# A change to a kernel

A Trainium2 kernel in raw Bass. Each change is traced through the code before it is run; then its result is given, and at the end why.

## The inputs

From the reference program:

~~~python
D_MODEL = 1024
BATCH = 1
SEQ = 512
DEPTH = 2
CHUNK = 64
N_MIXERS = 2
N_MLSTM = (DEPTH + 1) // 2
N_RGLRU = DEPTH // 2
ML_HEADS = 8
ML_QK_DIM = D_MODEL // 2 // ML_HEADS
ML_V_DIM = D_MODEL // ML_HEADS
ML_QK = ML_HEADS * ML_QK_DIM
ML_V = ML_HEADS * ML_V_DIM
ML_IN = 2 * ML_QK + 2 * ML_V + 2 * ML_HEADS
GATE_CAP = 15.0
ML_M_INIT = -1e30
LRU_WIDTH = D_MODEL
LRU_BLOCKS = 4
LRU_BLOCK = LRU_WIDTH // LRU_BLOCKS
CONV_WIDTH = 4
LRU_C = 8.0
_FF_RAW = -(-8 * D_MODEL // 3)
D_FF = -(-_FF_RAW // 256) * 256
EPS = 1e-6
kernel_name = "hybrid_mlstm_rglru_trunk"
~~~

The reference program's inputs, by name, type and shape:

~~~text
x: float32 [1, 512, 1024]
ml_w_in: float32 [1, 1024, 3088]
ml_b_if: float32 [1, 16]
ml_head_norm: float32 [1, 1024]
ml_w_out: float32 [1, 1024, 1024]
lru_w_in: float32 [1, 1024, 2048]
lru_conv_w: float32 [1, 4, 1024]
lru_conv_b: float32 [1, 1024]
lru_w_gate_a: float32 [1, 4, 256, 256]
lru_b_gate_a: float32 [1, 1024]
lru_w_gate_x: float32 [1, 4, 256, 256]
lru_b_gate_x: float32 [1, 1024]
lru_lambda: float32 [1, 1024]
lru_w_out: float32 [1, 1024, 1024]
norm_pre_mix: float32 [2, 1024]
norm_post_mix: float32 [2, 1024]
norm_pre_ffn: float32 [2, 1024]
norm_post_ffn: float32 [2, 1024]
ffn_w_gate: float32 [2, 1024, 2816]
ffn_w_up: float32 [2, 1024, 2816]
ffn_w_down: float32 [2, 2816, 1024]
~~~

## The kernel

This version passes the check below. Parts that the changes do not touch are left out, as marked.

~~~python
from contextlib import ExitStack
import numpy as np
import concourse.bass as bass
import concourse.mybir as mybir
F32 = mybir.dt.float32
F32R = mybir.dt.float32r
ALU = mybir.AluOpType
ACT = mybir.ActivationFunctionType
P = 128
D = 1024
S = 512
KT = D // P
TT = S // P
HALF = S // 2
# ... lines 15 to 21 left out
CONV = 4
FF = 2816
FT = FF // P
# ... lines 25 to 33 left out
N_U = N_DOWN0 + 2 * KT
# ... lines 35 to 41 left out
V_PREMIX, V_POSTMIX, V_PREFFN, V_POSTFFN, V_HEAD, V_CONVW, V_CONVB, V_LAM, V_BA = (
# ... lines 43 to 47 left out
def build(nc, a, out):
    ctx = ExitStack()
    with ctx:
# ... lines 51 to 56 left out
        vt = sb("vt", [P, P])
        vx = sb("vx", [P, KT])
        ident = sb("ident", [P, P])
        ones = sb("ones", [P, P])
# ... lines 61 to 73 left out
        accy = sb("accy", [P, S])
        hsq = sb("hsq", [P, KT, HALF])
        diag = sb("diag", [P, 2, P])
        sil = sb("sil", [P, 2, S])
        prod = sb("prod", [P, 2, S])
        region = free[0]
        acth = sb("acth", [P, FT, S], F32R)
        actl = sb("actl", [P, FT, S], F32R)
# ... lines 82 to 113 left out
        upad = sb("upad", [P, KT, CONV - 1 + S + 1])
# ... lines 115 to 120 left out
        lamc = sb("lamc", [P, 6, KT])
# ... lines 122 to 127 left out
        bank = [ctx.enter_context(nc.psum_tensor(f"bank{i}", [P, 512], F32))[:, :] for i in range(8)]
        M = bank[:4]
        SUM = bank[4:6]
        ROW = bank[6:8]
        def sem(name):
            return ctx.enter_context(nc.semaphore(name))
# ... lines 134 to 152 left out
        ysum = sem("ysum")
        ymean = sem("ymean")
        yroot = sem("yroot")
        ydiag = sem("ydiag")
        yrow = sem("yrow")
# ... lines 158 to 163 stand in the diff
        hdiag = sem("hdiag")
        hrow = sem("hrow")
        xf = sem("xf")
        xh = sem("xh")
        xl_v = sem("xl_v")
        xl = sem("xl")
        row_in = sem("row_in")
        gate_in = sem("gate_in")
        up_in = sem("up_in")
# ... lines 173 to 175 left out
        silu = sem("silu")
        prod_done = sem("prod_done")
        act_h = sem("act_h")
        act_l = sem("act_l")
# ... lines 180 to 207 left out
        upz = sem("upz")
# ... lines 209 to 225 left out
        lam_a = sem("lam_a")
        lam_v = sem("lam_v")
# ... lines 228 to 245 left out
        def item_ready(bd, i):
            n, base = first_block[bd], done_before[bd]
# ... lines 248 to 269 left out
        def gate_ready(layer, b, j, m):
            nu = (N_UP0, N_UP1)[layer]
# ... lines 272 to 278 left out
        def _(sp):
            def load(n, src, c=BC, slot=None, wait=None, landed=None):
                s = n % 2 if slot is None else slot
                if wait is None:
                    wait = n - 1 if n >= 2 else None
                if wait is not None:
# ... lines 285 to 313 left out
            def ffn(layer, nu, nd):
                wg, wu = rows(a["ffn_w_gate"][layer]), rows(a["ffn_w_up"][layer])
                wd = rows(a["ffn_w_down"][layer])
                with sp.Fori(0, FP) as j:
                    load(0, wg[:, :, bass.ds(j * BC, BC)], slot=0, wait=nu + 2 * j - 1)
                    load(1, wu[:, :, bass.ds(j * BC, BC)], slot=1, wait=nu + 2 * j)
                with sp.Fori(0, KT) as m:
                    load(0, wd[:, 0:DKT, bass.ds(m * P, P)], c=P, slot=0, wait=nd + 2 * m - 1)
                    load(1, wd[:, DKT:FT, bass.ds(m * P, P)], c=P, slot=1, wait=nd + 2 * m)
            ffn(0, N_UP0, N_DOWN0)
            for n in range(4):
                load(N_U + n, w_lru[:, :, D + n * BC:D + (n + 1) * BC])
# ... lines 326 to 340 left out
        def _(act):
            def hi(n, c=2048, slot=None, landed=None, used=None):
                s = n % 2 if slot is None else slot
                act.wait_ge(raw_in[s], 16 * (n // 2 + 1) if landed is None else landed)
                if used is None:
                    used = n - 1 if n >= 2 else None
                if used is not None:
                    act.wait_ge(w_used, used)
                act.activation(wh[s][:, 0:c], raw[s][:, 0:c], ACT.Copy).then_inc(hi_done, 1)
            def item(bd, i, bk, m0, nm, t0, nt, acc):
                act.wait_ge(*item_ready(bd, i))
                src = bank[bk][:, 0:nm * nt].rearrange("p (m t) -> p m t", m=nm)
                sq = sqy[:, 0:nm * nt].rearrange("p (m t) -> p m t", m=nm)
                act.activation(y[:, m0, t0:t0 + nt] if nm == 1 else y[:, m0:m0 + nm, t0:t0 + nt],
                               bank[bk][:, 0:nt] if nm == 1 else src, ACT.Copy)
                act.wait_ge(item_acc, acc)
                act.activation(sqy[:, 0:nt] if nm == 1 else sq,
                               bank[bk][:, 0:nt] if nm == 1 else src, ACT.Square).then_inc(item_out, 1)
            def items(bd, which, lst):
# ... lines 360 to 376 stand in the diff
                    act.activation(xsh[:, k, q * HALF:(q + 1) * HALF], y[:, k, q * HALF:(q + 1) * HALF],
                                   ACT.Copy).then_inc(xh, 1)
            def ffn(layer, nu, nd):
# ... lines 380 to 395 stand in the diff
                        hi(0, c, slot=0, landed=16 * ((nd + 2) // 2 + 1 + t) + 32 * i, used=nd + 1 + 2 * t + 4 * i)
                        hi(1, c, slot=1, landed=16 * ((nd + 2) // 2 + 1 + t) + 32 * i, used=nd + 2 + 2 * t + 4 * i)
                        down_item(bd, i, t)
                hi(nd + 14, c)
                hi(nd + 15, c)
# ... lines 401 to 403 left out
                act.activation(y[:, bass.ds(2 * i + t, 1), :].rearrange("p a t -> p (a t)"), bank[t][:, :], ACT.Copy)
                act.wait_ge(item_acc, accs_before[bd] + 1 + 2 * i + t)
                act.activation(sqy[:, :], bank[t][:, :], ACT.Square).then_inc(item_out, 1)
            def boundary(bd, lst, n, g):
# ... lines 408 to 414 stand in the diff
            for j in range(TT):
                act.wait_ge(x_in[j], 16)
                act.activation(y[:, 2 * j:2 * j + 2, :], xin[:, j, :].rearrange("p (a t) -> p a t", a=2),
                               ACT.Square, accum_out=small[:, 16 + j:17 + j]).then_inc(xsum, 1)
            hi(0)
# ... lines 420 to 423 left out
            hi(1)
            xs_hi(0, 1)
            hi(2)
            act.wait_ge(gates_mm, 1)
            act.wait_ge(g_v, 1)
            act.activation(tg[:, :], SUM[0][0:40, :], ACT.Tanh, bias=bif[0:40, 1:2], scale=1.0 / GATE_CAP).then_inc(g_a, 1)
            act.wait_ge(g_a, 1)
            act.activation(ge[0:8, :], tg[32:40, :], ACT.Exp, scale=-GATE_CAP).then_inc(g_a, 1)
            hi(3)
            act.wait_ge(g_v, 2)
            act.activation(gl_[0:8, :], gy[0:8, :], ACT.Ln).then_inc(g_a, 1)
            act.wait_ge(g_a, 3)
            act.activation(gi[0:8, :], gl_[0:8, :], ACT.Exp, scale=-1.0).then_inc(g_a, 1)
            hi(4)
            act.wait_ge(g_v, 5)
            act.activation(gem[0:8, :], gm[0:8, :], ACT.Exp, scale=-2.0).then_inc(g_a, 1)
            for n in range(5, 10):
                hi(n)
            OFF = [0, 512, 1024, 896]
            def decays(t):
# ... lines 444 to 446 left out
                for i in range(TT):
                    act.activation(dec[:, OFF[i]:OFF[i] + P], masked[t % 2][:, i, :], ACT.Exp,
                                   bias=ct[:, i, t:t + 1])
                for i in range(TT - 1):
                    last = act.activation(dec[:, OFF[i] + P:OFF[i] + S - P * i],
                                          SUM[0][:, (i + 1) * P:S], ACT.Exp, bias=ct[:, i, t:t + 1])
                last.then_inc(decs, 1)
            def square_nums(t):
# ... lines 455 to 457 left out
                for j in range(TT):
                    src = ROW[j // 2][:, (j % 2) * (DV + 1):(j % 2) * (DV + 1) + DV]
                    last = act.activation(hsq[:, j, 0:DV], src, ACT.Square, scale=float(DV) ** -0.5,
                                          accum_out=den[:, t % 2, 0, j:j + 1])
                last.then_inc(nsq, 1)
            def out_gate(t):
                act.wait_ge(*in_ready(16 + t))
                act.activation(sigo[:, t, :], SUM[1], ACT.Sigmoid).then_inc(in_a, 1)
# ... lines 466 to 469 left out
            for t in range(HEADS):
# ... lines 471 to 473 left out
                if t in (2, 4, 6):
                    hi(9 + t // 2)
                out_gate(t)
            square_nums(HEADS - 1)
            for t in range(HEADS):
                mix_hi(t)
                if t == HEADS - 3:
                    hi(13)
            items(0, [0, 1], ITEMS_OUT)
            hi(14)
            items(0, [2, 3], ITEMS_OUT)
            hi(15)
            boundary(0, ITEMS_OUT, N_UP0, V_PREFFN)
            ffn(0, N_UP0, N_DOWN0)
            boundary(1, ITEMS_DOWN, N_U, V_PREMIX + KT)
            CW3 = V_CONVW + 3 * KT
            def last_tap(k0, nk, t0, nt, i):
                act.wait_ge(u_out, i + 1)
                for m in range(nk):
                    k = k0 + m
                    last = act.activation(uc[:, k, t0:t0 + nt], upad[:, k, CONV - 1 + t0:CONV - 1 + t0 + nt],
                                          ACT.Identity, scale=vt[:, CW3 + k:CW3 + k + 1],
                                          bias=vt[:, V_CONVB + k:V_CONVB + k + 1])
                last.then_inc(uc_out, 1)
# ... lines 498 to 513 stand in the diff
                last_tap(k, 1, 0, S, k)
            hi(N_GB0)
            for k in (6, 7):
                last_tap(k, 1, 0, S, k)
            hi(N_GA)
# ... lines 519 to 525 left out
            hi(N_GX)
            for m in range(KT):
                act.wait_ge(*ga_ready(m, 0))
                act.activation(y[:, m, :], bank[2 + m % 2][:, :], ACT.Sigmoid,
                               bias=vt[:, V_BA + m:V_BA + m + 1]).then_inc(ga_out, 1)
            hi(N_GB1)
# ... lines 532 to 537 left out
            hi(N_GB1 + 1)
            act.wait_ge(lam_v, 3)
            act.wait_ge(w_used, N_GX + 1)
            act.wait_ge(ga_out, 2 * KT)
            for m in range(KT):
                act.activation(la[:, m, :], y[:, m, :], ACT.Exp, scale=lamc[:, 4, m:m + 1])
                act.activation(lt[:, m, :], y[:, m, :], ACT.Tanh, scale=lamc[:, 5, m:m + 1]).then_inc(ab, 1)
# ... lines 545 to 547 left out
            for g in range(1, 4):
                gelu(g)
                if g == 1:
                    hi(N_GB1 + 2)
                if g == 2:
                    hi(N_RGOUT)
# ... lines 554 to 556 left out
            hi(N_RGOUT + 1)
            items(2, [0, 1], ITEMS_OUT)
            hi(N_RGOUT + 2)
            items(2, [2, 3], ITEMS_OUT)
            hi(N_RGOUT + 3)
# ... lines 562 to 568 left out
        def _(pool):
# ... lines 570 to 574 left out
            def hsqr(p, q):
                root(small[:, 12 + 2 * q:14 + 2 * q], small[:, 8 + 2 * q:10 + 2 * q], 2, hmean, 2 * p + q + 1, hroot)
            def residual(bd, q):
                for k in range(KT):
                    pool.wait_ge(yscaled, 16 * bd + 8 * q + k + 1)
                    t = slice(q * HALF, (q + 1) * HALF)
                    pool.tensor_tensor(h[:, k, t], h[:, k, t], y[:, k, t], ALU.add).then_inc(h_up, 1)
# ... lines 582 to 586 left out
            def xs_lo(p, q):
                for k in range(1, KT, 2):
                    pool.wait_ge(xh, 16 * p + 8 * q + k + 1)
                    t = slice(q * HALF, (q + 1) * HALF)
                    pool.tensor_tensor(xsl[:, k, t], y[:, k, t], xsh[:, k, t].bitcast(F32),
                                       ALU.subtract).then_inc(xl_p, 1)
            def boundary(bd):
# ... lines 594 to 601 stand in the diff
            pool.memset(ident[:, :], 0.0).then_inc(consts, 1)
            pool.memset(ones[:, :], 1.0).then_inc(consts, 1)
            pool.memset(expo[:, :], -0.5).then_inc(consts, 1)
            pool.memset(mask[:, :], 0.0).then_inc(consts, 1)
            pool.memset(sel[:, :, :], 0.0).then_inc(consts, 1)
            pool.memset(v[:, :, :, DV:DV + 1], 1.0).then_inc(consts, 1)
            pool.wait_ge(consts, 6)
            pool.affine_select(out=ident[:, :], in_=ident[:, :], compare_op=ALU.not_equal, fill=1.0, base=0,
                               pattern=[[-1, P]], channel_multiplier=1).then_inc(consts, 1)
            pool.affine_select(out=mask[:, :], in_=mask[:, :], compare_op=ALU.is_ge, fill=NEG, base=0,
                               pattern=[[1, P]], channel_multiplier=-1).then_inc(consts, 1)
            pool.affine_select(out=sel[:, :, :], in_=sel[:, :, :], compare_op=ALU.not_equal, fill=1.0, base=0,
# ... lines 614 to 640 left out
            residual(3, 0)
            ysq(3, 1)
            residual(3, 1)
        @block.vector
        def _(dve):
            def lo(n, c=2048, slot=None, count=None):
                s = n % 2 if slot is None else slot
                dve.wait_ge(hi_done, n + 1 if count is None else count)
                dve.tensor_tensor(wl[s][:, 0:c], raw[s][:, 0:c], wh[s][:, 0:c].bitcast(F32),
                                  ALU.subtract).then_inc(lo_done, 1)
# ... lines 651 to 654 left out
            def mean(dst, src, done):
                dve.tensor_scalar(dst, src, 1.0 / D, EPS, ALU.mult, ALU.add).then_inc(done, 1)
            def to_diag(col, wait, at, done, free, free_at, diag=diag):
                dve.wait_ge(wait, at)
                if free is not None:
# ... lines 660 to 668 stand in the diff
                dve.wait_ge(item_out, items_before[bd] + i + 1)
                for m in range(nm):
                    dve.wait_ge(item_acc, accs_before[bd] + 1 + acc_ops(lst[:i]) + m)
                    dve.tensor_tensor(accy[:, t0:t0 + nt], accy[:, t0:t0 + nt], sqy[:, m * nt:(m + 1) * nt],
                                      ALU.add).then_inc(item_acc, 1)
            def ymeans(bd, q):
                dve.wait_ge(ysum, 2 * bd + q + 1)
                mean(small[:, 2 * q:2 * q + 2], SUM[q][:, 0:2], ymean)
            def scale_y(bd, q, g):
                dve.wait_ge(yrow, 2 * bd + q + 1)
                t = slice(q * HALF, (q + 1) * HALF)
                for k in range(KT):
                    dve.scalar_tensor_tensor(out=y[:, k, t], in0=y[:, k, t], scalar=vt[:, g + k:g + k + 1],
                                             in1=ROW[q][:, 0:HALF], op0=ALU.mult, op1=ALU.mult).then_inc(yscaled, 1)
            def hmeans(bd, q):
                dve.wait_ge(hsum, 2 * bd + q + 1)
                mean(small[:, 8 + 2 * q:10 + 2 * q], SUM[q][:, 4:6], hmean)
            def xs_build(p, q, g):
                dve.wait_ge(hrow, 2 * p + q + 1)
                t = slice(q * HALF, (q + 1) * HALF)
# ... lines 689 to 692 left out
                for k in range(KT):
                    dve.scalar_tensor_tensor(out=y[:, k, t], in0=h[:, k, t], scalar=vt[:, g + k:g + k + 1],
                                             in1=ROW[q][:, HALF:S], op0=ALU.mult, op1=ALU.mult).then_inc(xf, 1)
# ... lines 696 to 698 left out
            def next_input(bd, q, g_post, g_pre, n=None):
                dve.wait_ge(yrow, 2 * bd + q + 1)
                t = slice(q * HALF, (q + 1) * HALF)
                for k in range(KT + 3):
                    if k < KT:
                        dve.scalar_tensor_tensor(out=y[:, k, t], in0=y[:, k, t], scalar=vt[:, g_post + k:g_post + k + 1],
                                                 in1=ROW[q][:, 0:HALF], op0=ALU.mult, op1=ALU.mult).then_inc(yscaled, 1)
                    if k >= 3:
                        i = k - 3
                        dve.wait_ge(xh, 16 * (bd + 1) + 8 * q + i + 1)
# ... lines 709 to 716 stand in the diff
            def boundary(bd, lst, n, g_post, g_pre):
                a_items = [i for i in range(len(lst)) if lst[i][4] == HALF and lst[i][3] == 0]
                b_items = [i for i in range(len(lst)) if lst[i][4] == HALF and lst[i][3] == HALF]
                for i in a_items:
                    accumulate(bd, i, lst)
                ymeans(bd, 0)
                to_diag(4, yroot, 2 * bd + 1, ydiag, hrow, 2 * bd + 2)
                for i in b_items[:-1]:
                    accumulate(bd, i, lst)
                next_input(bd, 0, g_post, g_pre, n)
                accumulate(bd, b_items[-1], lst)
# ... lines 728 to 739 stand in the diff
                def rounded(dst_h, dst_l, src, n):
                    dve.wait_ge(prod_done, n)
# ... lines 742 to 768 stand in the diff
                        dve.wait_ge(*gate_ready(layer, 0, j, m))
                        dve.wait_ge(act_l, base + 2 * j)
                        dve.tensor_tensor(sil[:, m, :], bank[m][:, :], hrow_s[:, :], ALU.mult).then_inc(gate_in, 1)
                    lo(0, slot=0, count=nu + 3 + 2 * j)
                    for m in range(2):
                        n = base + 2 * j + m + 1
                        dve.wait_ge(*gate_ready(layer, 1, j, m))
                        dve.tensor_tensor(prod[:, m, :], bank[2 + m][:, :], hrow_s[:, :], ALU.mult).then_inc(up_in, 1)
                        dve.wait_ge(up_in, n)
                        dve.wait_ge(silu, n)
                        dve.tensor_tensor(prod[:, m, :], sil[:, m, :], prod[:, m, :], ALU.mult).then_inc(prod_done, 1)
                        rounded(acth[:, bass.ds(2 * j + m, 1), :].rearrange("p a t -> p (a t)"),
                                actl[:, bass.ds(2 * j + m, 1), :].rearrange("p a t -> p (a t)"), prod[:, m, :], n)
                    lo(0, slot=1, count=nu + 4 + 2 * j)
                bd = 2 * layer + 1
                clear_acc(bd)
                c = DKT * P
                with dve.Fori(0, 6) as m:
                    lo(0, c, slot=0, count=nd + 3 + 2 * m)
                    lo(0, c, slot=1, count=nd + 4 + 2 * m)
                    dve.wait_ge(item_out, items_before[bd] + 1 + m)
                    dve.wait_ge(item_acc, accs_before[bd] + 1 + m)
                    dve.tensor_tensor(accy[:, :], accy[:, :], sqy[:, :], ALU.add).then_inc(item_acc, 1)
                lo(nd + 14, c)
                lo(nd + 15, c)
# ... lines 794 to 801 left out
            dve.tensor_copy(vt[:, :], bank[0][:, 0:P])
# ... lines 803 to 805 left out
            to_diag(12, hroot, 1, hdiag, None, 0)
            to_diag(14, hroot, 2, hdiag, None, 0, diag=diag_b)
            lo(0)
# ... lines 809 to 811 left out
            lo(1)
            xs_build(0, 1, V_PREMIX)
            dve.wait_ge(gw_in, 64)
            dve.tensor_scalar(bif[0:40, 1:2], bif[0:40, 0:1], 1.0 / GATE_CAP, None, ALU.mult).then_inc(g_v, 1)
            def q_out(i):
                dve.wait_ge(*in_ready(i))
                q, m0 = i // 2, 2 * (i % 2)
                dve.tensor_scalar(qT[:, m0:m0 + 2, q * HALF:(q + 1) * HALF],
                                  bank[i][:, :].rearrange("p (m t) -> p m t", m=2), float(DK) ** -0.5, None,
                                  ALU.mult).then_inc(in_v, 1)
# ... lines 822 to 829 left out
            dve.tensor_scalar(gy[0:G, :], ge[0:G, :], 1.0, None, ALU.add).then_inc(g_v, 1)
            dve.memset(gz[0:G, :], 0.0)
            dve.wait_ge(g_v, 2)
            dve.scalar_tensor_tensor(out=gd[0:G, :], in0=gy[0:G, :], scalar=-1.0, in1=ge[0:G, :],
                                     op0=ALU.add, op1=ALU.subtract).then_inc(g_v, 1)
            dve.wait_ge(g_a, 4)
            dve.wait_ge(g_v, 3)
            dve.tensor_tensor(gd[0:G, :], gd[0:G, :], gi[0:G, :], ALU.mult).then_inc(gT, 1)
# ... lines 838 to 840 left out
            dve.tensor_tensor_scan(out=gB[0:G, :], data0=glf[0:G, :], data1=gz[0:G, :], initial=0.0,
                                   op0=ALU.add, op1=ALU.add).then_inc(g_v, 1)
            dve.tensor_tensor_scan(out=gm[0:G, :], data0=glf[0:G, :], data1=gli[0:G, :], initial=NEG,
                                   op0=ALU.add, op1=ALU.max).then_inc(g_v, 1)
# ... lines 845 to 858 left out
            dve.tensor_copy(emt[:, :, :], SUM[1][:, 32:64].rearrange("p (j h) -> p j h", j=TT)).then_inc(gT_out, 1)
# ... lines 860 to 869 left out
            def add_mask(t):
# ... lines 871 to 873 left out
                dve.tensor_tensor(masked[t % 2][:, :, :], SUM[0][:, :].rearrange("p (j l) -> p j l", j=TT),
                                  mask[:, None, :].to_broadcast([P, TT, P]), ALU.add).then_inc(msk, 1)
            def weigh(t):
# ... lines 877 to 882 left out
                dve.tensor_tensor(pt[t % 2][:, 1024:1280], dec[:, 1024:1280], M[2][:, 0:256],
                                  ALU.mult).then_inc(ptd, 1)
            def denominators(t):
# ... lines 886 to 894 left out
                dve.tensor_tensor(d[:, 1, :], d[:, 1, :], d[:, 1, :], ALU.mult).then_inc(den_step, 1)
# ... lines 896 to 898 left out
                dve.scalar_tensor_tensor(out=d[:, 2, :], in0=d[:, 1, :], scalar=EPS, in1=d[:, 0, :],
                                         op0=ALU.mult, op1=ALU.add).then_inc(dens, 1)
            def normalise(t):
# ... lines 902 to 904 left out
                for j in range(TT):
                    src = ROW[j // 2][:, (j % 2) * (DV + 1):(j % 2) * (DV + 1) + DV]
                    last = dve.tensor_scalar(nsc[t % 2][:, j, :], src, den[:, t % 2, 3, j:j + 1], None, ALU.mult)
                last.then_inc(nscd, 1)
            def gate_out(t):
                dve.wait_ge(nT, t + 1)
                dve.wait_ge(in_a, t + 1)
                dve.scalar_tensor_tensor(out=y[:, t, :], in0=M[3][:, :], scalar=vt[:, V_HEAD + t:V_HEAD + t + 1],
                                         in1=sigo[:, t, :], op0=ALU.mult, op1=ALU.mult).then_inc(ym, 1)
            for t in range(HEADS + 2):
# ... lines 915 to 920 left out
                if t in (2, 4, 6):
                    lo(9 + t // 2)
# ... lines 923 to 927 left out
            lo(13)
            clear_acc(0)
            for i in range(4):
                if i % 2:
                    lo(14 + i // 2)
                accumulate(0, i, ITEMS_OUT)
# ... lines 934 to 949 stand in the diff
                else:
                    dve.tensor_tensor(upad[:, k0:k0 + nk, CONV - 1 + t0:CONV - 1 + t0 + nt],
                                      bank[bk][:, :].rearrange("p (m t) -> p m t", m=2),
                                      hrow_s[:, None, t0:t0 + nt].to_broadcast([P, nk, nt]), ALU.mult).then_inc(u_out, 1)
            def gb_row(g, b0):
                for m in range(2):
                    dve.wait_ge(*gb_ready(g, m))
                    dve.tensor_tensor(gel[:, 2 * g + m, :], bank[b0 + m][:, :], hrow_s[:, :],
                                      ALU.mult).then_inc(gb_in, 1)
            def convolve(k, ready):
                dve.wait_ge(uc_out, ready)
                for j in range(CONV - 1):
                    if j:
                        dve.wait_ge(conv, 3 * k + j)
# ... lines 964 to 973 stand in the diff
                if k == 4:
                    u_in(4, 1, 0, S, 0, 4)
                    u_in(5, 1, 0, S, 1, 5)
                if k == 6:
                    lo(N_GB0)
                    u_in(6, 1, 0, S, 2, 6)
                    u_in(7, 1, 0, S, 3, 7)
                convolve(k, 3 if k < 2 else 4 if k < 4 else k + 1)
            lo(N_GA)
            gb_row(0, 0)
            dve.wait_ge(lam_a, 2)
            dve.reciprocal(lamc[:, 4, :], lamc[:, 2, :])
            dve.scalar_tensor_tensor(out=lamc[:, 5, :], in0=lamc[:, 2, :], scalar=-1.0, in1=lamc[:, 1, :],
                                     op0=ALU.add, op1=ALU.subtract).then_inc(upz, 1)
            dve.wait_ge(upz, 2)
            dve.tensor_tensor(lamc[:, 4, :], lamc[:, 4, :], lamc[:, 5, :], ALU.mult).then_inc(upz, 1)
            dve.wait_ge(upz, 3)
            dve.tensor_tensor(lamc[:, 3, :], lamc[:, 4, :], lamc[:, 3, :], ALU.subtract).then_inc(upz, 1)
            dve.wait_ge(upz, 4)
            dve.scalar_tensor_tensor(out=lamc[:, 2, :], in0=vt[:, V_LAM:V_LAM + KT], scalar=0.0, in1=lamc[:, 3, :],
                                     op0=ALU.min, op1=ALU.add).then_inc(upz, 1)
            dve.wait_ge(upz, 5)
            dve.tensor_scalar(lamc[:, 4, :], lamc[:, 2, :], LRU_C, None, ALU.mult)
            dve.tensor_scalar(lamc[:, 5, :], lamc[:, 2, :], -LRU_C, None, ALU.mult).then_inc(lam_v, 1)
            lo(N_GX)
            for m in range(KT):
                if m == 2:
                    lo(N_GB1)
                dve.wait_ge(ga_out, KT + m + 1)
                dve.wait_ge(ul, m + 1)
                dve.tensor_tensor(uc[:, m, :], uc[:, m, :], sgi[:, m % 2, :], ALU.mult).then_inc(iu, 1)
            lo(N_GB1 + 1)
            gb_row(1, 0)
            for m in range(KT):
                dve.wait_ge(ab, m + 1)
                dve.tensor_tensor(y[:, m, :], la[:, m, :], la[:, m, :], ALU.mult).then_inc(rsq, 1)
                dve.wait_ge(rsq, m + 1)
                dve.scalar_tensor_tensor(out=lt[:, m, :], in0=y[:, m, :], scalar=1.0, in1=lt[:, m, :],
                                         op0=ALU.add, op1=ALU.mult).then_inc(one_a2, 1)
            for m in range(KT):
                dve.wait_ge(roots, m // 4 + 1)
                dve.wait_ge(iu, m + 1)
                dve.tensor_tensor(uc[:, m, :], lt[:, m, :], uc[:, m, :], ALU.mult).then_inc(rsq, 1)
                dve.wait_ge(rsq, KT + 2 * m + 1)
                dve.tensor_tensor_scan(out=y[:, m, :], data0=la[:, m, :], data1=uc[:, m, :], initial=0.0,
                                       op0=ALU.mult, op1=ALU.add).then_inc(rsq, 1)
                dve.wait_ge(rsq, KT + 2 * m + 2)
                dve.wait_ge(gb_out, m + 1)
                dve.tensor_tensor(lt[:, m, :], y[:, m, :], gel[:, m, :], ALU.mult).then_inc(ry, 1)
# ... lines 1023 to 1040 left out
            to_diag(4, yroot, 7, ydiag, hrow, 8)
# ... lines 1042 to 1044 left out
            to_diag(6, yroot, 8, ydiag, yrow, 7)
# ... lines 1046 to 1052 left out
        def _(pe):
# ... lines 1054 to 1057 left out
            def split_block(n, mm, dst, t0, nt, ready=None, between={}):
                s = n % 2
                for k in range(KT):
                    if k in between:
                        between[k]()
                    if ready is not None:
                        ready(k)
                    c = slice(mm * P, (mm + 1) * P)
                    last = products(dst, kview(wh[s])[:, k, c], kview(wl[s])[:, k, c],
                                    xsh[:, k, t0:t0 + nt], xsl[:, k, t0:t0 + nt], k == 0, k == KT - 1)
                return last
            def full_block(n, banks, done, waits=None, ready=None):
                pe.wait_ge(lo_done, n + 1)
                for mm in range(2):
                    if waits is not None:
                        waits(mm)
                    last = split_block(n, mm, banks[mm], 0, S, ready if mm == 0 else None)
                    last.then_inc(w_used if mm else done, 1)
            def sum_y(bd, q, accs):
                pe.wait_ge(item_acc, accs)
                for j in range(2):
                    t = q * HALF + j * P
                    last = pe.matmul(SUM[q][:, j:j + 1], accy[:, t:t + P], ones[:, 0:1], start=(j == 0),
                                     stop=(j == 1), skip_group_check=True)
                last.then_inc(ysum, 1)
            def row_y(bd, q):
                pe.wait_ge(ydiag, 2 * bd + q + 1)
# ... lines 1085 to 1095 stand in the diff
                pe.matmul(ROW[q][:, HALF:S], ones[:, :], diag[:, :, :].rearrange("p a t -> p (a t)"),
                          start=True, stop=True).then_inc(hrow, 1)
            def mix_ready(even, odd):
                return lambda k: pe.wait_ge(odd if k % 2 else even, k // 2 + 1)
            def xs_ready(p, q):
                def ready(k):
                    if p:
                        pe.wait_ge(xl, 16 * (p - 1) + 8 * q + k + 1)
                    elif k % 2 == 0:
                        pe.wait_ge(xl_v, 8 * p + 4 * q + k // 2 + 1)
                    else:
                        pe.wait_ge(xl_p, 8 * p + 4 * q + k // 2 + 1)
                return ready
            def first_two(n, p, done, bd=None):
                dn = done if isinstance(done, tuple) else (done, done)
                for b in range(2):
                    pe.wait_ge(lo_done, n + b + 1)
                    for mm in range(2):
                        between = {}
# ... lines 1115 to 1135 stand in the diff
                sum_y(bd, 1, accs_before[bd] + 1 + acc_ops(lst[:nb]))
            def sum_y_a(bd):
                lst, na, _ = accs_after[bd]
                sum_y(bd, 0, accs_before[bd] + 1 + acc_ops(lst[:na]))
            def out_proj(bd, n, ready):
                base = items_before[bd]
                full_block(n, [M[0], M[1]], item_done, ready=ready)
                full_block(n + 1, [M[2], M[3]], item_done)
                for b in range(2):
                    pe.wait_ge(lo_done, n + 3 + b)
                    pe.wait_ge(item_out, base + b + 1)
                    for mm in range(2):
                        last = split_block(n + 2 + b, mm, M[b][:, mm * HALF:(mm + 1) * HALF], 0, HALF)
                    last.then_inc(item_done, 1)
                for b in range(2):
                    pe.wait_ge(item_out, base + b + 3)
                    for mm in range(2):
                        between = {}
                        if b == 0 and mm == 1:
                            between = {0: lambda: sum_y_a(bd), 5: lambda: row_y(bd, 0)}
                        last = split_block(n + 2 + b, mm, M[2 + b][:, mm * HALF:(mm + 1) * HALF], HALF, HALF,
                                           between=between)
                    last.then_inc(w_used, 1)
            def down_part(s, part, dst, t0, nt, between={}):
                for k in range(DKT):
                    if k in between:
                        between[k]()
                    kk = part * DKT + k
                    last = products(dst, kview(wh[s], P)[:, k, :], kview(wl[s], P)[:, k, :],
                                    acth[:, kk, t0:t0 + nt], actl[:, kk, t0:t0 + nt],
                                    kk == 0, kk == FT - 1)
                return last
            def ffn(layer, nu, nd):
                base = 22 * layer
                bd = 2 * layer + 1
                first_two(nu, bd, (gate_done, up_done), bd - 1)
                with pe.Fori(1, FP) as j:
                    for b, done in ((0, gate_done), (1, up_done)):
                        pe.wait_ge(lo_done, nu + 1 + b + 2 * j)
                        for mm in range(2):
                            if b == 0:
                                pe.wait_ge(gate_in, base + 2 * j - 1 + mm)
                                if mm:
                                    pe.wait_ge(up_in, base + 2 * j - 1)
                            else:
                                pe.wait_ge(up_in, base + 2 * j - 1 + mm)
# ... lines 1182 to 1185 left out
                            last.then_inc(w_used if mm else done, 1)
                pe.wait_ge(gate_in, base + 22)
                pe.wait_ge(act_l, base + 20)
                it = items_before[bd]
                with pe.Fori(0, 3) as i:
                    for t in range(2):
                        pe.wait_ge(item_out, it - 1 + t + 2 * i)
                        for part in range(2):
                            pe.wait_ge(lo_done, nd + 1 + part + 2 * t + 4 * i)
                            if part:
                                pe.wait_ge(act_l, base + 22)
                            down_part(part, part, M[t][:, :], 0, S).then_inc(w_used, 1)
                pe.wait_ge(item_out, it + 5)
                for part in range(2):
                    pe.wait_ge(lo_done, nd + 13 + part)
                    down_part(part, part, M[0][:, :], 0, S).then_inc(w_used, 1)
                pe.wait_ge(item_out, it + 6)
                for part in range(2):
                    pe.wait_ge(lo_done, nd + 15 + part)
                    last = down_part(part, part, M[1][:, 0:HALF], 0, HALF)
                last.then_inc(item_done, 1)
                pe.wait_ge(up_in, base + 22)
                down_part(0, 0, M[2][:, 0:HALF], HALF, HALF,
                          {5: lambda: sum_y_a(bd), 9: lambda: row_y(bd, 0)}).then_inc(w_used, 1)
# ... lines 1210 to 1231 left out
            for b in range(2):
                full_block(N_K + b, [M[2 * b], M[2 * b + 1]], in_done,
                           waits=lambda mm, b=b: pe.wait_ge(in_v, 2 * b + mm + 1))
# ... lines 1235 to 1255 left out
            def scores(t):
                if t:
                    pe.wait_ge(decs, t)
                pe.matmul(SUM[0][:, :], sel[:, t, :], z[:, :], start=True, stop=True).then_inc(mrow, 1)
# ... lines 1260 to 1283 left out
            def out_gate(t):
# ... lines 1285 to 1288 left out
                split_block(N_O + t // 2, t % 2, SUM[1], 0, S).then_inc(w_used if t % 2 else in_done, 1)
# ... lines 1290 to 1303 left out
            for b in range(2):
                full_block(N_U + 2 + b, [M[2 * b], M[2 * b + 1]], u_done,
                           waits=lambda mm, b=b: pe.wait_ge(u_out, 2 * b + mm + 1))
            full_block(N_GB0, [M[0], M[1]], gb_done, waits=lambda mm: pe.wait_ge(u_out, 5 + mm))
# ... lines 1308 to 1320 left out
            for b in range(3):
                def bank_read(mm, b=b):
                    if b == 1:
                        pe.wait_ge(ga_out, 16)
                    else:
                        pe.wait_ge(gb_out, (1 if b == 0 else 3) + mm)
# ... lines 1327 to 1365 left out
~~~

## The check

Each version is built for the chip and then run in the instruction-level simulator with its race detector on. The run must end, and the outputs must be finite and agree with the reference within bounds. A version can fail by a data race, a semaphore race, a deadlock, NaN or inf, wrong values, a read of memory that it has not written, or a refusal by the build. The simulator fills memory that was never written with NaN and refuses most reads of bytes that still belong to an earlier tile.

## Change 1, to the kernel above

~~~diff
--- before.py
+++ after.py
@@ -158,6 +158,7 @@
         yscaled = sem("yscaled")
         h_up = sem("h_up")
         h_sq = sem("h_sq")
+        h_acc = sem("h_acc")
         hsum = sem("hsum")
         hmean = sem("hmean")
         hroot = sem("hroot")
@@ -360,17 +361,15 @@
                 for i in which:
                     item(bd, i, *lst[i],
                          accs_before[bd] + 1 + acc_ops(lst[:i]))
-            def next_input(bd, q, g, n=None):
+            def next_input(bd, q, g):
                 for k in range(KT):
                     act.wait_ge(h_up, 16 * bd + 8 * q + k + 1)
                     act.activation(xsh[:, k, q * HALF:(q + 1) * HALF], h[:, k, q * HALF:(q + 1) * HALF],
                                    ACT.Copy, scale=vt[:, g + k:g + k + 1]).then_inc(xh, 1)
                     if k == 0 and (q == 1 or bd):
-                        act.wait_ge(hsum, 2 * bd + q)
+                        act.wait_ge(h_acc, 3 * (2 * bd + q))
                     act.activation(hsq[:, k, :], h[:, k, q * HALF:(q + 1) * HALF],
                                    ACT.Square).then_inc(h_sq, 1)
-                    if n is not None and k == 2:
-                        hi(n)
             def xs_hi(p, q):
                 for k in range(KT):
                     act.wait_ge(xf, 16 * p + 8 * q + k + 1)
@@ -380,16 +379,16 @@
                 base = 22 * layer
                 for q in range(2):
                     act.wait_ge(gate_in, base + q + 1)
-                    act.activation(sil[:, :, 0:HALF], sil[:, :, 0:HALF], ACT.Silu).then_inc(silu, 1)
+                    t = slice(q * HALF, (q + 1) * HALF)
+                    act.activation(sil[:, :, t], sil[:, :, t], ACT.Silu).then_inc(silu, 1)
+                    hi(nu + 2 + q)
                 with act.Fori(1, FP) as j:
-                    hi(0, slot=0, landed=16 * (nu // 2 + 1) + 16 * j, used=nu - 1 + 2 * j)
-                    hi(1, slot=1, landed=16 * (nu // 2 + 1) + 16 * j, used=nu + 2 * j)
                     for m in range(2):
                         act.wait_ge(gate_in, base + 2 * j + m + 1)
                         act.activation(sil[:, m, :], sil[:, m, :], ACT.Silu).then_inc(silu, 1)
+                    hi(0, slot=0, landed=16 * (nu // 2 + 2) + 16 * j, used=nu + 1 + 2 * j)
+                    hi(1, slot=1, landed=16 * (nu // 2 + 2) + 16 * j, used=nu + 2 + 2 * j)
                 c = DKT * P
-                hi(nd, c)
-                hi(nd + 1, c)
                 bd = 2 * layer + 1
                 with act.Fori(0, 3) as i:
                     for t in range(2):
@@ -408,7 +407,8 @@
                 a_items = [i for i in range(len(lst)) if lst[i][4] == HALF and lst[i][3] == 0]
                 b_items = [i for i in range(len(lst)) if lst[i][4] == HALF and lst[i][3] == HALF]
                 items(bd, a_items + b_items[:-1], lst)
-                next_input(bd, 0, g, n)
+                hi(n)
+                next_input(bd, 0, g)
                 items(bd, b_items[-1:], lst)
                 hi(n + 1)
                 next_input(bd, 1, g)
@@ -498,16 +498,16 @@
             def u_hi(k):
                 act.wait_ge(conv, 3 * k + 3)
                 act.activation(uch[:, k, :], uc[:, k, :], ACT.Copy).then_inc(uh, 1)
-            act.wait_ge(lam_v, 1)
-            act.activation(lamc[:, 1, :], lamc[:, 0, :], ACT.Exp, scale=-1.0).then_inc(lam_a, 1)
-            act.wait_ge(lam_v, 2)
-            act.activation(lamc[:, 3, :], lamc[:, 2, :], ACT.Ln).then_inc(lam_a, 1)
             last_tap(0, 2, 0, HALF, 0)
             last_tap(2, 2, 0, HALF, 1)
             hi(N_U + 2)
             last_tap(0, 2, HALF, HALF, 2)
             last_tap(2, 2, HALF, HALF, 3)
             hi(N_U + 3)
+            act.wait_ge(lam_v, 1)
+            act.activation(lamc[:, 1, :], lamc[:, 0, :], ACT.Exp, scale=-1.0).then_inc(lam_a, 1)
+            act.wait_ge(lam_v, 2)
+            act.activation(lamc[:, 3, :], lamc[:, 2, :], ACT.Ln).then_inc(lam_a, 1)
             for k in range(4):
                 u_hi(k)
             for k in (4, 5):
@@ -594,8 +594,8 @@
                 ysq(bd, 0)
                 residual(bd, 0)
                 ysq(bd, 1)
+                residual(bd, 1)
                 hsqr(bd + 1, 0)
-                residual(bd, 1)
                 hsqr(bd + 1, 1)
             pool.memset(gw[:, :, :], 0.0).then_inc(cz, 1)
             pool.memset(bif[:, :], 0.0).then_inc(cz, 1)
@@ -660,9 +660,13 @@
                     dve.wait_ge(free, free_at)
                 dve.tensor_scalar(diag[:, 0, :], ident[:, :], small[:, col:col + 1], None, ALU.mult)
                 dve.tensor_scalar(diag[:, 1, :], ident[:, :], small[:, col + 1:col + 2], None, ALU.mult).then_inc(done, 1)
+            def second_row(bd):
+                hmeans(bd, 1)
+                to_diag(14, hroot, 2 * bd + 4, hdiag, hrow, 2 * bd + 3)
+                row_copy(bd, 1)
             def clear_acc(bd):
                 if bd:
-                    dve.wait_ge(ysum, 2 * bd)
+                    dve.wait_ge(hsum, 2 * bd)
                 dve.memset(accy[:, :], 0.0).then_inc(item_acc, 1)
             def accumulate(bd, i, lst):
                 _, m0, nm, t0, nt = lst[i]
@@ -709,8 +713,17 @@
                         dve.scalar_tensor_tensor(out=xsl[:, i, t], in0=h[:, i, t], scalar=vt[:, g_pre + i:g_pre + i + 1],
                                                  in1=xsh[:, i, t].bitcast(F32), op0=ALU.mult,
                                                  op1=ALU.subtract).then_inc(xl, 1)
-                        if n is not None and i == 2:
+                        if n is not None and i == 0:
                             lo(n)
+            def add_up(bd, q):
+                at = 3 * (2 * bd + q)
+                dve.wait_ge(h_sq, 16 * bd + 8 * q + 8)
+                dve.tensor_tensor(hsq[:, 0:4, :], hsq[:, 0:4, :], hsq[:, 4:8, :], ALU.add).then_inc(h_acc, 1)
+                dve.wait_ge(h_acc, at + 1)
+                dve.tensor_tensor(hsq[:, 0:2, :], hsq[:, 0:2, :], hsq[:, 2:4, :], ALU.add).then_inc(h_acc, 1)
+                dve.wait_ge(h_acc, at + 2)
+                dve.tensor_tensor(accy[:, q * HALF:(q + 1) * HALF], hsq[:, 0, :], hsq[:, 1, :],
+                                  ALU.add).then_inc(h_acc, 1)
             def row_copy(bd, q):
                 dve.wait_ge(hrow, 2 * bd + q + 3)
                 dve.tensor_copy(hrow_s[:, q * HALF:(q + 1) * HALF], ROW[q][:, HALF:S]).then_inc(row_in, 1)
@@ -728,12 +741,12 @@
                 ymeans(bd, 1)
                 lo(n + 1)
                 to_diag(6, yroot, 2 * bd + 2, ydiag, yrow, 2 * bd + 1)
+                add_up(bd, 0)
+                next_input(bd, 1, g_post, g_pre)
                 hmeans(bd, 0)
-                next_input(bd, 1, g_post, g_pre)
+                add_up(bd, 1)
                 to_diag(12, hroot, 2 * bd + 3, hdiag, yrow, 2 * bd + 2)
                 row_copy(bd, 0)
-                hmeans(bd, 1)
-                to_diag(14, hroot, 2 * bd + 4, hdiag, hrow, 2 * bd + 3)
             def ffn(layer, nu, nd):
                 base = 22 * layer
                 row = 4 * layer
@@ -742,27 +755,30 @@
                     dve.tensor_copy(dst_h, src).then_inc(act_h, 1)
                     dve.wait_ge(act_h, n)
                     dve.tensor_tensor(dst_l, src, dst_h.bitcast(F32), ALU.subtract).then_inc(act_l, 1)
-                def half(q):
+                def scaled(q):
                     t = slice(q * HALF, (q + 1) * HALF)
                     gate, up = (bank[2 * q + i][:, :].rearrange("p (m t) -> p m t", m=2) for i in range(2))
                     r = hrow_s[:, None, t].to_broadcast([P, 2, HALF])
-                    n = base + q + 1
                     dve.wait_ge(*gate_ready(layer, 0, 0, q))
                     dve.wait_ge(row_in, row + q + 1)
-                    if layer or q:
-                        dve.wait_ge(act_l, n - 1)
-                    dve.tensor_tensor(sil[:, :, 0:HALF], gate, r, ALU.mult).then_inc(gate_in, 1)
+                    if layer:
+                        dve.wait_ge(act_l, base)
+                    dve.tensor_tensor(sil[:, :, t], gate, r, ALU.mult).then_inc(gate_in, 1)
                     dve.wait_ge(*gate_ready(layer, 1, 0, q))
-                    dve.tensor_tensor(prod[:, :, 0:HALF], up, r, ALU.mult).then_inc(up_in, 1)
+                    dve.tensor_tensor(prod[:, :, t], up, r, ALU.mult).then_inc(up_in, 1)
+                def half(q):
+                    t = slice(q * HALF, (q + 1) * HALF)
+                    n = base + q + 1
                     dve.wait_ge(up_in, n)
                     dve.wait_ge(silu, n)
-                    dve.tensor_tensor(prod[:, :, 0:HALF], sil[:, :, 0:HALF], prod[:, :, 0:HALF],
-                                      ALU.mult).then_inc(prod_done, 1)
-                    rounded(acth[:, 0:2, t], actl[:, 0:2, t], prod[:, :, 0:HALF], n)
+                    dve.tensor_tensor(prod[:, :, t], sil[:, :, t], prod[:, :, t], ALU.mult).then_inc(prod_done, 1)
+                    rounded(acth[:, 0:2, t], actl[:, 0:2, t], prod[:, :, t], n)
+                scaled(0)
+                second_row(2 * layer)
+                lo(nu + 2)
+                scaled(1)
                 half(0)
-                row_copy(2 * layer, 1)
                 half(1)
-                lo(nu + 2)
                 lo(nu + 3)
                 with dve.Fori(1, FP) as j:
                     for m in range(2):
@@ -934,16 +950,9 @@
             boundary(0, ITEMS_OUT, N_UP0, V_POSTMIX, V_PREFFN)
             ffn(0, N_UP0, N_DOWN0)
             boundary(1, ITEMS_DOWN, N_U, V_POSTFFN, V_PREMIX + KT)
-            row_copy(1, 1)
-            dve.scalar_tensor_tensor(out=lamc[:, 0, :], in0=vt[:, V_LAM:V_LAM + KT], scalar=-1.0,
-                                     in1=vt[:, V_LAM:V_LAM + KT], op0=ALU.mult, op1=ALU.max).then_inc(lam_v, 1)
-            dve.wait_ge(lam_a, 1)
-            dve.tensor_scalar(lamc[:, 2, :], lamc[:, 1, :], 1.0, None, ALU.add).then_inc(lam_v, 1)
-            dve.memset(upad[:, :, 0:CONV - 1], 0.0).then_inc(upz, 1)
-            dve.wait_ge(upz, 1)
             def u_in(k0, nk, t0, nt, bk, i):
                 dve.wait_ge(*u_ready(i))
-                dve.wait_ge(row_in, 4)
+                dve.wait_ge(row_in, 3 if t0 + nt == HALF else 4)
                 if nk == 1:
                     dve.tensor_tensor(upad[:, k0, CONV - 1:CONV - 1 + S], bank[bk][:, :], hrow_s[:, :],
                                       ALU.mult).then_inc(u_out, 1)
@@ -964,10 +973,18 @@
                     w = V_CONVW + j * KT + k
                     dve.scalar_tensor_tensor(out=uc[:, k, :], in0=upad[:, k, j:j + S], scalar=vt[:, w:w + 1],
                                              in1=uc[:, k, :], op0=ALU.mult, op1=ALU.add).then_inc(conv, 1)
-            for i in range(4):
-                u_in(2 * (i % 2), 2, HALF * (i // 2), HALF, i, i)
-                if i == 2:
-                    lo(N_U + 2)
+            u_in(0, 2, 0, HALF, 0, 0)
+            u_in(2, 2, 0, HALF, 1, 1)
+            second_row(1)
+            lo(N_U + 2)
+            u_in(0, 2, HALF, HALF, 2, 2)
+            u_in(2, 2, HALF, HALF, 3, 3)
+            dve.scalar_tensor_tensor(out=lamc[:, 0, :], in0=vt[:, V_LAM:V_LAM + KT], scalar=-1.0,
+                                     in1=vt[:, V_LAM:V_LAM + KT], op0=ALU.mult, op1=ALU.max).then_inc(lam_v, 1)
+            dve.wait_ge(lam_a, 1)
+            dve.tensor_scalar(lamc[:, 2, :], lamc[:, 1, :], 1.0, None, ALU.add).then_inc(lam_v, 1)
+            dve.memset(upad[:, :, 0:CONV - 1], 0.0).then_inc(upz, 1)
+            dve.wait_ge(upz, 1)
             for k in range(KT):
                 if k == 2:
                     lo(N_U + 3)
@@ -1085,11 +1102,11 @@
                 pe.matmul(ROW[q][:, 0:HALF], ones[:, :], diag[:, :, :].rearrange("p a t -> p (a t)"),
                           start=True, stop=True).then_inc(yrow, 1)
             def sum_h(bd, q):
-                for k in range(KT):
-                    pe.wait_ge(h_sq, 16 * bd + 8 * q + k + 1)
-                    for j in range(2):
-                        last = pe.matmul(SUM[q][:, 4 + j:5 + j], hsq[:, k, j * P:(j + 1) * P], ones[:, 0:1],
-                                         start=(k == 0 and j == 0), stop=(k == KT - 1), skip_group_check=True)
+                pe.wait_ge(h_acc, 3 * (2 * bd + q) + 3)
+                for j in range(2):
+                    t = q * HALF + j * P
+                    last = pe.matmul(SUM[q][:, 4 + j:5 + j], accy[:, t:t + P], ones[:, 0:1], start=(j == 0),
+                                     stop=(j == 1), skip_group_check=True)
                 last.then_inc(hsum, 1)
             def row_h(p, q, diag=diag):
                 pe.wait_ge(hdiag, 2 * p + q + 1)
@@ -1115,21 +1132,21 @@
                         if bd is not None and b == 0 and mm == 1:
                             between = {0: lambda: sum_y_b(bd)}
                         if bd is not None and b == 1 and mm == 0:
-                            between = {0: lambda: sum_h(bd, 0), 4: lambda: row_y(bd, 1)}
+                            between = {3: lambda: row_y(bd, 1)}
+                        if bd is not None and b == 1 and mm == 1:
+                            between = {4: lambda: sum_h(bd, 0)}
                         last = split_block(n + b, mm, M[b][:, mm * HALF:(mm + 1) * HALF], 0, HALF,
                                            xs_ready(p, 0) if b == 0 and mm == 0 else None, between)
                     last.then_inc(dn[b], 1)
                 for b in range(2):
                     for mm in range(2):
+                        between = {}
+                        if bd is not None:
+                            between = [[{}, {4: lambda: row_h(p, 0)}],
+                                       [{4: lambda: sum_h(bd, 1)}, {6: lambda: row_h(p, 1)}]][b][mm]
                         last = split_block(n + b, mm, M[2 + b][:, mm * HALF:(mm + 1) * HALF], HALF, HALF,
-                                           xs_ready(p, 1) if b == 0 and mm == 0 else None)
+                                           xs_ready(p, 1) if b == 0 and mm == 0 else None, between)
                     last.then_inc(w_used, 1)
-                    if bd is not None:
-                        if b == 0:
-                            row_h(p, 0)
-                            sum_h(bd, 1)
-                        else:
-                            row_h(p, 1)
             accs_after = {0: (ITEMS_OUT, 6, 8), 1: (ITEMS_DOWN, 8, 9), 2: (ITEMS_OUT, 6, 8), 3: (ITEMS_DOWN, 8, 9)}
             def sum_y_b(bd):
                 lst, _, nb = accs_after[bd]
~~~

### Trace

**1. Hunks, in order.**
- New semaphore `h_acc`.
- ACT `next_input`: no `hi(n)` inside; the `hsq` reuse wait becomes `h_acc >= 3*(2*bd+q)`.
- ACT `ffn`: silu on column halves of `sil`; `hi(nu+2)`, `hi(nu+3)` inside the q loop; the Fori's `hi` runs two blocks ahead, after the silus; `hi(nd, c)`, `hi(nd+1, c)` removed.
- ACT `boundary`: `hi(n)` before `next_input(bd, 0)`.
- ACT: the lamc Exp/Ln move behind `hi(N_U+3)`.
- Pool: `residual(bd, 1)` before both `hsqr`.
- DVE: `second_row`; `clear_acc` waits `hsum`; `lo(n)` at i == 0; `add_up` (hsq, accy, h_acc); boundary reordered; `scaled`/`half` split; u_in, lamc and upad pad memset reordered.
- PE: `sum_h` reads `accy`; `sum_y_b` stays put; `row_y`, `sum_h`, `row_h` sit at new k positions in `first_two`.

**2. Does every `h_acc` wait have its increments?** `add_up(bd,q)` adds three, starting at 3(2bd+q). Order on DVE is (0,0),(0,1),(1,0)..., reaching 3, 6, 9, 12, 15, 18. `sum_h` waits at+3. ACT waits 3 for (0,1), 6 for (1,0), 9 for (1,1), 12 for (2,0). Each is the end of the preceding `add_up`, after its last read of hsq, so ACT's rewrite of `hsq[:, k, :]` is ordered. `add_up` waits `h_sq >= 16bd+8q+8`, all eight squares. Its in-place halving is elementwise at identical addresses, with a wait between stages, as the Trainium skill's Vector page demands for a same-engine read after write. The values 0:4+4:8, 0:2+2:4, 0+1 sum all eight k.

**3. accy is reused; can a `sum_y` still be reading it?** `add_up(bd,0)` follows `ymeans(bd, 1)`, which waits `ysum >= 2bd+2`, both sum_y calls complete. The final accumulate precedes that through `item_acc`. `add_up(bd,1)` writes only the other half while `sum_h(bd,0)` may be reading the first. The next clear waits `hsum >= 2*bd`, which for bd = 1 is 2: `sum_h(0,1)` done. Ordered.

**4. PSUM for `sum_h`.** It writes columns 4 and 5 of SUM[q]; j=0 has start, j=1 does not. The start clears the bank's bits, so column 5 overwrites, as the PSUM page describes. The y sums in columns 0:2 were already read. `hmeans` reads after `hsum`. While PE writes SUM[0], DVE is in `next_input(bd,1)` on ROW[1], or waiting; no same-bank pair.

**5. Boundary walked for a cycle, bd=0, n=N_UP0.** ACT: items up to M[2]'s second half, then `hi(n)` needs `w_used >= n-1`, the last use of block n-2. That is the same PE increment which finishes M[2]'s second half in `out_proj`. Inside it PE needs `row_y(0,0)`, whose ydiag DVE issues before `b_items[:-1]`. No cycle.

DVE `next_input(0,0)` at k=3 waits xh 17, incremented by ACT after `hi(n)`, then `lo(n)` finds hi_done. PE b=0 needs lo_done n+1 and xl 1..8; mm=1 runs `sum_y_b` after the last accumulate. DVE then runs `ymeans(0,1)`, `lo(n+1)` (ACT's `hi(n+1)` precedes its second next_input), `to_diag(6)` (Pool's `ysq(0,1)` comes after residual 0).

**6. Second half of the boundary.** `add_up(0,0)` waits h_sq 8, all from ACT's first next_input: present. `next_input(0,1)` waits yrow 2: PE at b=1 mm=0 k=3, with lo_done n+2 already set. `hmeans(0,0)` waits hsum 1: PE b=1 mm=1 k=4, needs h_acc 3. Pool now runs `residual(0,1)` first; its yscaled comes from `next_input(0,1)`, ahead of hmeans, so `hsqr(1,0)` is reached. `add_up(0,1)` needs h_sq 16 from ACT, which needs residual 1 and `h_acc` 3 from `add_up(0,0)`. `to_diag(12)` waits hroot 3 and yrow 2. `row_copy(0,0)` waits hrow 3: PE second half b=0 mm=1 k=4, before which xl 9..16 are done. It closes.

**7. `second_row` in ffn: can PE starve it?** `scaled(0)` needs M[0], M[1], finished in the first half, and row_in base 4*layer+1, set by `row_copy(bd,0)`. `hmeans(0,1)` waits hsum 2, from b=1 mm=0 k=4 of the second half, needing h_acc 6. `to_diag(14)` waits hrow 3 before rewriting diag, then PE's `row_h(1,1)` at b=1 mm=1 k=6 gets hdiag 4. `row_copy` gets hrow 4. `scaled(1)` needs M[3], later in that same block, after `second_row` has fed PE. Counts for layer 1: hrow 7, 8; the final `to_diag(4, yroot, 7, ydiag, hrow, 8)` is met.

**8. sil and prod halves.** scaled(0) and scaled(1) use disjoint columns, and ACT's silu q waits gate_in base+q+1. `half(0)` and `half(1)` wait up_in and silu n, so RAW is covered. In the loop j=1 waits `act_l >= base+2`, both halves finished. PE j=1: M[0] needs gate_in base+1; M[1] needs gate_in base+2 and up_in base+1; M[2] follows that gate_in base+2 wait; M[3] needs up_in base+2. Every old reader is covered.

**9. hi pipeline numbers.** `hi(nu+2)`: used nu+1, landed 16((nu+2)/2+1). Fori j=1 is block nu+4: landed 16(nu//2+3), used nu+3; both match n-1 and n//2+1. Middle, j=5: block nu+12, landed 16(nu//2+7), used nu+11. Last, j=10: block nu+22 = nd, landed 16(nu//2+12), used nd-1.

These replace the removed hi(nd), hi(nd+1), but with 2048 columns instead of 1408. The additional raw columns hold the older gate/up data, written and not being loaded; the wh slot is free by w_used. DVE's `lo(0, slot=0, count=nu+3+2*j)` at j=10 already covers block nd at 2048.

Trip j ordering: DVE gate_in for both m, ACT silus, `hi` slot 0 waits gate block j used, DVE `lo`; up work; `hi` slot 1 waits up block j used, `lo` slot 1. PE trip j uses weights from trip j-1. No cycle.

**10. The pad memset after u_in: does anyone read the pads first?** ACT `last_tap` reads `upad[:, k, CONV - 1 + t0:...]`, from column 3. Only `convolve` reads columns 0:3, after `upz >= 1`. u_in writes from column 3 on. Safe.

**11. lam order.** DVE issues u_in 0, 1, second_row, `lo(N_U+2)`, u_in 2, 3, then lam_v 1 and waits lam_a 1. ACT reaches Exp after last_tap 3 (u_out 4, given) and `hi(N_U+3)`, needing w_used N_U+2, the end of first_two, fed by second_row. Then lam_v 2 and Ln. `convolve(0)` waits uc_out 3, already issued. u_in half one needs row_in 3 (`row_copy(1,0)`), half two 4 (second_row). `lo(N_U+3)` at k=2 finds hi done.

**12. Left-out lines.** `gate_ready`, `u_ready` and the `region` reuse behind upad are unseen; u_in still follows PE's down matmuls through u_ready on PE's in-order queue.

**13. Weighing.** No fault was met. The riskiest new access is `add_up` overwriting accy after `sum_y`, closed by `dve.wait_ge(ysum, 2 * bd + q + 1)` in `ymeans(bd, 1)`, and for the following clear by `dve.wait_ge(hsum, 2 * bd)`. The expectation is that the version passes; the remaining doubt lies in the unseen lines.

Verdict before the run: it passes the check (chance of passing: 90 in 100).

### Result

The version passed the check.

## Why change 1 passed

A near version deadlocked:

~~~text
DeadlockException: Deadlock detected!
simulate(): machine quiescent with 38 timeline(s) still parked — deadlock:
  core 0 I-1363: parked on SemWait { wait: SyncWait { sync_type: semaphore, id: 133, ant_name: Some("hmean"), wait_mode: sem_ge_imm, wait_value: Some(6), wait_reg: None }, receive_overhead_ns: 35 }
  core 0 I-2197: parked on SemWait { wait: SyncWait { sync_type: semaphore, id: 141, ant_name: Some("row_in"), wait_mode: sem_ge_imm, wait_value: Some(4), wait_reg: None }, receive_overhead_ns: 7 }
[cut]
~~~

From that version to this one:

~~~diff
--- before.py
+++ after.py
@@ -953,5 +953,5 @@
             def u_in(k0, nk, t0, nt, bk, i):
                 dve.wait_ge(*u_ready(i))
-                dve.wait_ge(row_in, 4)
+                dve.wait_ge(row_in, 3 if t0 + nt == HALF else 4)
                 if nk == 1:
                     dve.tensor_tensor(upad[:, k0, CONV - 1:CONV - 1 + S], bank[bk][:, :], hrow_s[:, :],
~~~

The riskiest place is the second projection, where the row copies are now split. `row_copy` raises `row_in` by one per call: (0,0), (0,1), (1,0), then (1,1), which gives 4. The last call now sits in `second_row(1)`, and the vector queue issues it after `u_in(0, 2, 0, HALF, 0, 0)` and `u_in(2, 2, 0, HALF, 1, 1)`.

The line `dve.wait_ge(row_in, 3 if t0 + nt == HALF else 4)` keeps it right. The first two calls read only `hrow_s` columns below `HALF`, and copy 3 fills those. Calls covering the second half, or all of `S`, wait for 4.

The near version waited for 4 in every call. I-2197, parked on `row_in` at 4, is likely the vector engine's first `u_in`. The increment it needs stands behind it on its own queue.

`hmeans(1, 1)`, first in `second_row(1)`, would bring `hmean` to 6. So I-1363, parked on 6, is likely Pool's `hsqr(2, 1)`, whose wait is `2 * p + q + 1`.

The rule comes from the code: a wait cannot be met by an increment issued later on the same in-order queue. The Trainium skill's PSUM page says the VectorE queue is strict FIFO.

The re-timed sums also hold: `add_up` rewrites `accy` only after the `ysum` wait in `ymeans(bd, 1)`.

The trace in hindsight. The forecast was right. Step 11 decided it: it placed `second_row` between the two pairs of `u_in` calls and matched half one to `row_in` 3 and half two to 4, which is the point where the near version hung. It did not ask what a wait for 4 would do there, and step 13 named `accy` as the riskiest access instead; the waits it quoted for that do order it.

One remark in step 3 does not match the code: `sum_h(bd, 0)` cannot still be reading `accy` when `add_up(bd, 1)` writes, because `hmeans(bd, 0)` stands before that call on the vector queue and waits for the `hsum` increment of `sum_h(bd, 0)`. The step's conclusion stands.

Step 9 rested on left-out constants (`nd` equal to `nu` + 22, 1408 columns), and steps 7, 11 and 12 on the unseen `gate_ready` and `u_ready`. The pass settles those doubts for the simulator run only; nothing was run on a chip.

To carry over. When a producer call is moved later on one engine's in-order queue, recount every semaphore wait issued ahead of it on that queue, and check that none asks for an increment that now stands behind it on that queue, and that each still covers the columns it reads.
